# A change to a kernel

A Trainium2 kernel in Tile. Each change is traced through the code before it is run; then its result is given, and at the end why.

## The inputs

From the reference program:

~~~python
D_MODEL = 1024
BATCH = 1
SEQ = 512
DEPTH = 1
D_CONV = 1024
CONV_K = 31
D_RNN = 1280
LRU_HEADS = 16
LRU_BLOCK = D_RNN // LRU_HEADS
LRU_CONV_K = 4
LRU_C = 8.0
D_FF = ((int(math.ceil(8 * D_MODEL / 3)) + 255) // 256) * 256
IN_SPLITS = (2 * D_CONV, D_RNN, D_RNN, D_MODEL, D_MODEL)
D_IN = sum(IN_SPLITS)
EPS = 1e-6
D_FF_2 = 2816
N_MOD = 9
GLA_HEADS = 4
GLA_DK = D_MODEL // 2
GLA_DV = D_MODEL
GLA_HK = GLA_DK // GLA_HEADS
GLA_HV = GLA_DV // GLA_HEADS
GLA_RANK = 16
GLA_TAU = 16.0
GLA_CHUNK = 64
FOX_HEADS = 16
FOX_HD = D_MODEL // FOX_HEADS
FOX_W = FOX_HEADS * FOX_HD
Q_BLOCK = 128
SPLITS = (GLA_DK, GLA_DK, GLA_DV, GLA_RANK, GLA_DV, FOX_W, FOX_W, FOX_W, FOX_HEADS, D_MODEL, D_MODEL)
IN_COLS = 2 * GLA_DK + 2 * GLA_DV + GLA_RANK + 3 * FOX_W + FOX_HEADS + 2 * D_MODEL
_drawn_inputs = setup_inputs
def setup_inputs(seed=0):
    out = dict(first_inputs(seed))
    for name, value in second_inputs(seed + 1).items():
        if name != "x":
            out[name + "_2"] = value
    return out
def setup_inputs(seed=0):
    import zlib
    import numpy as np
    out = dict(_drawn_inputs(seed))
    spreads = {}
    factors = {'norm1_g': 4.742,
     'b_in': 2.683,
     'conv_dw_b': 10.443,
     'conv_ln_g': 28.54,
     'conv_ln_b': 29.64,
     'conv_b_out': 20.989,
     'lru_conv_b': 3.307,
     'lru_ba': 29.467,
     'lru_bx': 25.29,
     'norm2_g': 11.569,
     'norm_f_g': 2.668,
     'g_post_2': 3.064,
     'b_a_2': 4.912,
     'b_f_2': 52.408,
     'g_gla_2': 64.879,
     'w_pb_2': 4.3}
    for name, (base, spread) in spreads.items():
        noise = np.random.default_rng([zlib.crc32(name.encode()), seed]).standard_normal(out[name].shape)
        drawn = base * np.exp(spread * noise) if base else spread * noise
        out[name] = __import__('jax').numpy.asarray(drawn.astype(out[name].dtype))
    for name, factor in factors.items():
        out[name] = (out[name] * factor).astype(out[name].dtype)
    return out
~~~

## The kernel

This version passes the check below. Parts that the changes do not touch are left out, as marked.

~~~python
from collections import deque
from contextlib import ExitStack
import numpy as np
import concourse.bass as bass
import concourse.tile as tile
from concourse import mybir
from concourse.masks import make_identity
F32 = mybir.dt.float32
F32R = mybir.dt.float32r
BF16 = mybir.dt.bfloat16
U8 = mybir.dt.uint8
I32 = mybir.dt.int32
# ... lines 13 to 15 left out
P = 128
T = 512
D = 1024
KT = D // P
NFF = 2816 // P
NRNN = 1280 // P
EPS = 1e-6
FULL = (0, T)
HALVES = ((0, T // 2), (T // 2, T))
# ... lines 25 to 30 left out
COL = {}
_n = 0
for _name, _w in _COLS:
    COL[_name] = _n
    _n += _w
NCOL = _n
LRU_PAIRS = [
    [k for k in range(5) if any(
        h * 80 < (m + 1) * P and (h + 1) * 80 > m * P and h * 80 < (k + 1) * P and (h + 1) * 80 > k * P
        for h in range(8))]
    for m in range(5)
]
def build(tc, I, O, dbg=None):
    nc = tc.nc
    ctx = ExitStack()
    PS = bass.MemoryType.PSUM
    cp = ctx.enter_context(tc.tile_pool(name="cp", bufs=1))
    wp = ctx.enter_context(tc.tile_pool(name="wp", bufs=1))
# ... lines 49 to 57 stand in the diff
        return f"{s}_{uid[0]}"
    def at(dt=F32, n="a"):
        return ap.tile([P, T], dt, tag="a", bufs=NA, name=nm(n))
    def small(w=4, n="s", dt=F32):
        return sp.tile([P, 8], dt, tag="s", bufs=24, name=nm(n))[:, :w]
    def pmm():
        return pp.tile([P, T], F32, tag="mm", bufs=3, name=nm("mm"))
    def pax():
        return pp.tile([P, T], F32, tag="ax", bufs=5, name=nm("ax"))
    act = nc.scalar.activation
    V = nc.vector
    G = nc.gpsimd
    mm = nc.tensor.matmul
# ... lines 71 to 80 left out
    def add(units, fn, own=0.0, frac=1.0):
        us = sum(u[2] * u[3] / P * (0.647 * frac - 0.143) for u in units if u[0] == "w")
        steps.append((units, fn, us - own))
    def wunits(name, m, ktiles, cut):
        out, k = [], 0
        for c in cut:
            out.append(("w", I[name][m][:, k:k + c, :], c, P, (name, m, k)))
            k += c
        assert k == ktiles
        return out
    def split(src, hi, lo, eng=None):
        act(hi, src, AF.Copy)
        (eng or V).tensor_tensor(lo, src, hi, ALU.subtract)
    def mm3(out, whi, wlo, xh, xl, start, stop):
        mm(out, whi, xh, start=start, stop=False)
        mm(out, whi, xl, start=False, stop=False)
        mm(out, wlo, xh, start=False, stop=stop)
    def gemm(out, W, rhs, r=FULL, k0=0, K=None, M=P):
        K = len(rhs) if K is None else K
        k = k0
# ... lines 101 to 107 stand in the diff
    NEXT = object()
    def later(us, fn):
        bg.append((us, fn))
    def runbg(us):
        credit[0] = min(credit[0] + us, 8.0)
        while bg and (bg[0] is NEXT or credit[0] >= 0.5 * bg[0][0]):
            it = bg.popleft()
            if it is NEXT:
# ... lines 116 to 120 left out
    def flush(W=None):
# ... lines 122 to 127 left out
    def defer(n, fn):
        deferred.append((now[0] + n, fn))
# ... lines 130 to 132 left out
        for _, fn in due:
# ... lines 134 to 145 left out
        for _ in range(3):
# ... lines 147 to 161 left out
    def rms_diag(acc, r, scale=1.0 / D):
# ... lines 163 to 168 left out
    def rms_rows(acc, r, scale=1.0 / D):
        return bcast2(rms_diag(acc, r, scale), (r[1] - r[0]) // P)
    def sumsq(acc, src, r, first, scale=1.0, eng=None):
# ... lines 172 to 178 left out
    def pairs(n):
        return [(at(F32R, "hi"), at(F32R, "lo")) for _ in range(n)]
    def rs(t, r):
        return t[:, r[0]:r[1]]
# ... lines 183 to 198 left out
        act(e, e, AF.Exp, scale=-1.0)
# ... lines 200 to 219 left out
    ada = {"n": 0}
    def ada_step():
        n = ada["n"]
        if n >= 72:
            return
        ada["n"] += 1
        def fn(W):
            w = W[0][:, 0]
            if n == 0:
                ada["c"] = crow
                nc.gpsimd.dma_start(crow, I["c_2"].partition_broadcast(P))
                act(crow, crow, AF.Silu)
            V.scalar_tensor_tensor(w, w, 1.0, crow, ALU.mult, ALU.mult, accum_out=mods[:, n:n + 1])
        add([("raw", I["w_ada"][n], 1, D)], fn, own=1.2)
# ... lines 234 to 236 left out
    H = {}
# ... lines 238 to 257 left out
    def glu_step(m):
        st = {}
# ... lines 260 to 264 left out
        def fg(W):
            pg = pmm()
# ... lines 267 to 272 left out
                def f():
                    if d0 == 0:
                        cv["p"] = [pax(), pax()]
                    for d in range(d0, d1):
                        w = dcol["hdw"][:, m * 31 + 30 - d:m * 31 + 31 - d]
                        acc = cv["p"][d % 2]
                        delay(acc, u, d, w, col("conv_dw_b", m), first=d < 2)
                return f
            def total():
                CV[m] = at(n="cv")
                act(CV[m], cv["p"][0], AF.Copy)
# ... lines 284 to 288 left out
        add(wunits("w_in", m, KT, [8]), fa)
        add(wunits("w_in", 8 + m, KT, [8]), fg, own=0.6)
    def conv_sum(m):
        if m == 1:
            H["cs"] = at(n="lnm")
            G.tensor_tensor(H["cs"], CV[0], CV[1], ALU.add)
        elif m > 1:
            G.tensor_tensor(H["cs"], H["cs"], CV[m], ALU.add)
    XB = [None] * NRNN
    XBP = [None] * NRNN
    def rx_step(j):
        def fn(W):
            pz = pmm()
            gemm(pz, W, H["h"])
            z, xb = at(n="rx"), at(n="xb")
            act(z, pz, AF.Identity, bias=col("b_in", 16 + j))
            for d in range(4):
                delay(xb, z, d, col("lru_conv_w", j * 4 + 3 - d), col("lru_conv_b", j))
            XB[j] = xb
            def parts():
                XBP[j] = (at(F32R, "xbh"), at(F32R, "xbl"))
                split(xb, *XBP[j])
            defer(2, parts)
        add(wunits("w_in", 16 + j, KT, [8]), fn, own=2.7)
    GT = {}
    def gate_step(g, m):
        j = g * 5 + m
        ks = LRU_PAIRS[m]
        def fn(W):
            (hi, lo, kc), = W
            n = len(ks)
            for q, nmq in ((0, "hba"), (1, "hbx")):
# ... lines 321 to 327 stand in the diff
            r, ith = GT[0, j], GT[1, j]
            tt = at(n="tt")
            act(tt, r, AF.Tanh, bias=pdec[:, j:j + 1], scale=pdec[:, j:j + 1])
            act(r, r, AF.Exp, bias=ndec[:, j:j + 1], scale=ndec[:, j:j + 1])
            a2 = at(n="a2")
            act(a2, r, AF.Square)
            V.scalar_tensor_tensor(tt, a2, 1.0, tt, ALU.add, ALU.mult)
            V.scalar_tensor_tensor(XB[j], ith, 1.0, XB[j], ALU.add, ALU.mult)
            GT[2, j] = tt
        kc = 2 * len(ks)
        add([("w", I[f"lru_w{m}"][g], kc, P)], fn, own=1.2)
    def scan_step(g):
        def fn(W):
            for m in range(5):
                j = g * 5 + m
                act(GT[2, j], GT[2, j], AF.Sqrt, scale=0.25)
            for m in range(5):
                j = g * 5 + m
                V.tensor_tensor(XB[j], XB[j], GT[2, j], ALU.mult)
                V.tensor_tensor_scan(XB[j], GT[0, j], XB[j], 0.0, ALU.mult, ALU.add)
        add([], fn, own=6.0)
    HB = [None] * NRNN
    def rg_step(j):
        def fn(W):
            pz = pmm()
            gemm(pz, W, H["h"])
            ge = at(n="ge")
            act(ge, pz, AF.Gelu_apprx_tanh, bias=col("b_in", 26 + j))
            V.tensor_tensor(ge, ge, XB[j], ALU.mult)
            HB[j] = (at(F32R, "hbh"), at(F32R, "hbl"))
            split(ge, *HB[j])
# ... lines 359 to 365 left out
    def yb_step(m):
        st = {}
        def fz(W):
            pz = pmm()
            gemm(pz, W, H["h"])
            th = at(n="thb")
            act(th, pz, AF.Tanh, bias=dcol["hb_in"][:, 44 + m:45 + m], scale=0.5)
            st["th"] = th
        def fy(W):
            py = pmm()
            gemm(py, W, HB)
            V.scalar_tensor_tensor(st["th"], st["th"], 1.0, py, ALU.add, ALU.mult)
            YB[m] = st["th"]
        add(wunits("w_in", 44 + m, KT, [8]), fz)
        add(wunits("lru_w_out", m, NRNN, [5, 5]), fy, own=0.6)
        if m >= 4:
            ada_step()
    U2 = []
    def ln_mean():
        pc = pax()
        rstat(pc, [H["cs"]], FULL)
# ... lines 387 to 390 left out
    def ln_var(m):
        V.tensor_tensor(CV[m], CV[m], H["mean"], ALU.subtract)
        sumsq(H["lnv"], CV[m], FULL, m == 0)
    def ln_rstd():
        H["lnr"] = rms_rows(H["lnv"], FULL)
    def ln_out(m):
        V.tensor_tensor(CV[m], CV[m], H["lnr"], ALU.mult)
        act(CV[m], CV[m], AF.Silu, bias=col("conv_ln_b", m), scale=col("conv_ln_g", m))
# ... lines 399 to 411 left out
    M1, TA = [], [None] * KT
    def ga_step(m):
        def fn(W):
            pz = pmm()
            gemm(pz, W, H["h"])
            TA[m] = at(n="tha")
            act(TA[m], pz, AF.Tanh, bias=dcol["hb_in"][:, 36 + m:37 + m], scale=0.5)
        add(wunits("w_in", 36 + m, KT, [8]), fn)
        ada_step()
    def ya_step(m):
        def fn(W):
            py = pmm()
            gemm(py, W, U2)
            y = at(n="ya")
            act(y, py, AF.Identity, bias=col("conv_b_out", m))
            V.scalar_tensor_tensor(y, TA[m], 1.0, y, ALU.add, ALU.mult)
            V.tensor_tensor(y, y, YB[m], ALU.add)
            hi, lo = at(F32R, "m1h"), at(F32R, "m1l")
            act(hi, y, AF.Copy, scale=0.5)
            V.scalar_tensor_tensor(lo, y, 0.5, hi, ALU.mult, ALU.subtract)
            M1.append((hi, lo))
        add(wunits("conv_w_out", m, KT, [8]), fn, own=1.8)
        ada_step()
# ... lines 435 to 441 left out
    def frac(r):
        return (r[1] - r[0]) / T
    def product(name, src, cuts, done, ms, r, own, back=False, between=None):
        st = {}
        K = sum(cuts)
        todo = []
        k0 = 0
        for c in cuts:
            todo += [(m, k0, c) for m in ms]
            k0 += c
        if back:
            todo.reverse()
        count = {m: 0 for m in ms}
        for m, k0, c in todo:
            count[m] += 1
            n = count[m]
            def fn(W, m=m, k0=k0, c=c, n=n):
                if n == 1:
                    st[m] = pmm()
# ... lines 461 to 467 stand in the diff
            add([("w", I[name][m][:, k0:k0 + c, :], c, P, (name, m, k0))], fn, frac=frac(r),
                own=own if n == len(cuts) else 0.0)
            if between:
                between()
    def boundary(name, src, cuts, done, nfull, epi, first_half=None, between=None):
        for m in range(nfull):
            product(name, src, cuts, done, [m], FULL, 0.6, between=between)
        last = list(range(nfull, KT))
        product(name, src, cuts, done, last, HALVES[0], 0.34)
        add([], lambda W: bg.extend(epi(HALVES[0])))
        product(name, src, cuts, done, last, HALVES[1], 0.34, back=True)
        add([], flush)
        add([], lambda W: bg.extend(epi(HALVES[1])))
        if first_half:
            first_half(HALVES[0])
        add([], flush)
    def acc_sumsq(key, src, m, r, scale=1.0):
        if key not in H:
# ... lines 486 to 490 left out
        sumsq(H[key], src, r, first, scale=scale)
# ... lines 492 to 496 left out
            def f():
                ts = []
                for m in range(m0, m0 + 4):
                    t = at(n="ht")
                    pre(m, rs(t, r), R[0])
                    ts.append(t)
                for m in range(m0, m0 + 4):
                    post_split(m, rs(ts[m - m0], r), r)
# ... lines 505 to 507 left out
    def post_split(m, t, r):
        h, l = H["h"][m]
        h, l = rs(h, r), rs(l, r)
        if SH[0] is None:
            split(t, h, l)
        else:
            sh = SH[0](m)
            act(h, t, AF.Identity, bias=sh)
            V.scalar_tensor_tensor(l, t, sh, h, ALU.add, ALU.subtract)
    def n2_half(r):
# ... lines 518 to 524 stand in the diff
        def end():
            if r[1] == T:
                del H["acc"]
                SH[0] = lambda m: mods[:, m:m + 1]
        return [(1.3, f0)] + normed(r, R, pre) + [(0.0, end)]
    CUT22 = [8, 7, 7]
    NH = 6
    NF = 4
    def ffn_pair(u, PF, j, r, back=False, between=None):
        st = {}
        def fin():
            s = rs(st["s"], r)
            V.tensor_tensor(s, s, rs(st["u"], r), ALU.mult)
# ... lines 538 to 541 left out
        def fg(W):
            pg = pmm()
# ... lines 544 to 559 left out
    def ffn_first(u, PF):
        def f(r):
            for j in range(NH):
                ffn_pair(u, PF, j, r) if r[0] == 0 else ffn_pair(u, PF, NH - 1 - j, r, True)
        return f
    def ffn_rest(u, PF, between=None):
        ffn_first(u, PF)(HALVES[1])
        for j in range(NH, NFF):
            ffn_pair(u, PF, j, FULL, between=between)
    PF1, PF2, PF3 = [], [], []
    u1 = lambda j: wunits("ffn_w1", j, KT, [8]) + wunits("ffn_w3", j, KT, [8])
    u2 = lambda j: wunits("w_gu1", j, KT, [8]) + wunits("w_gu1", NFF + j, KT, [8])
    u3 = lambda j: wunits("w_gu2", j, KT, [8]) + wunits("w_gu2", NFF + j, KT, [8])
    boundary("w_mix_out", M1, [8], mix_done, 0, n2_half, ffn_first(u1, PF1))
    def ada_between():
        ada_step()
        ada["h"] = ada.get("h", 0) + 1
        if ada["h"] % 4 == 0:
            ada_step()
    ffn_rest(u1, PF1, ada_between)
    def mods_done(W):
        V.tensor_tensor(mods, mods, col("b_ada_2", 0, 72), ALU.add)
        for i in range(3):
            c = slice(8 * i, 8 * i + 8)
# ... lines 584 to 588 left out
    def ffn1_done(ps, m, r):
        V.tensor_tensor(rs(X[m], r), rs(X[m], r), ps, ALU.add)
        acc_sumsq("acc", rs(X[m], r), m, r)
        acc_sumsq("acc2", rs(X[m], r), m, r, scale=col("norm_f_g", m))
    def nf_half(r):
# ... lines 594 to 600 stand in the diff
            a, b = small(nt), small(nt)
            V.tensor_scalar(a, pc[:, :nt], 1.0 / D, EPS, ALU.mult, ALU.add)
            r1 = rsqrt(a, nt)
            V.scalar_tensor_tensor(b, pc[:, nt:2 * nt], 1.0 / D, r1, ALU.mult, ALU.mult)
            V.tensor_tensor(b, b, r1, ALU.mult)
            V.tensor_scalar(b, b, EPS, None, ALU.add)
            r2 = rsqrt(b, nt)
            V.tensor_tensor(r2, r2, r1, ALU.mult)
            R[0] = bcast(r2, nt)
            R1[0] = bcast(r1, nt)
        def pre(m, t, R):
            V.scalar_tensor_tensor(t, rs(X[m], r), gfp[:, m:m + 1], R, ALU.mult, ALU.mult)
# ... lines 613 to 618 left out
    def ada_rest():
        ada_step()
        if ada["n"] == 72 and "end" not in ada:
            ada["end"] = True
            add([], mods_done)
    boundary("ffn_w2", PF1, CUT22, ffn1_done, NF, nf_half, ffn_first(u2, PF2), ada_rest)
    assert "end" in ada
    def y_done(i, ps, m, r):
        if "Y" not in H:
            H["Y"] = [None] * KT
        if H["Y"][m] is None:
# ... lines 630 to 636 stand in the diff
            nt = (r[1] - r[0]) // P
            def f0():
                Ry[0] = rms_diag(H["accy"], r)
            def upd(m0):
                def f():
                    for m in range(m0, m0 + 2):
                        y, x = rs(Y[m], r), rs(X[m], r)
                        V.tensor_tensor(y, y, Ry[0], ALU.mult)
                        V.tensor_tensor(x, x, y, ALU.add)
                        if last:
                            nc.sync.dma_start(O["out"][m][:, r[0]:r[1]], x)
                        else:
                            acc_sumsq("accx", x, m, r)
# ... lines 650 to 656 stand in the diff
                Ry[0] = bcast2(Ry[0], nt)
            def f3():
                R[0] = bcast2(R[0], nt)
            def pre(m, t, R):
                V.scalar_tensor_tensor(t, rs(X[m], r), gp[:, 8 * (i + 1) + m:8 * (i + 1) + m + 1], R,
                                       ALU.mult, ALU.mult)
            def end():
                if r[1] == T:
                    del H["accy"], H["Y"]
                    H.pop("accx", None)
            out = [(1.3, f0), (0.0, f1)] + [(1.5, upd(m)) for m in range(0, KT, 2)]
            if not last:
# ... lines 669 to 672 left out
    HK, HV, HD = 128, 256, 64
# ... lines 674 to 702 left out
    Q, K_, LA, S = [None] * 4, [None] * 4, [None] * 4, {}
    VA, VB, OA, RW = [[], []], [[], []], [], {}
    QH, KH, PR, PTT, OB = {}, {}, {}, {}, [None] * KT
    def small_half(r):
        def fn(W):
            ps = pmm()
            gemm(ps[0:48, r[0]:r[1]], W, H["h"], r, M=48)
            if "al" not in S:
                S["al"], S["fz"] = at(n="al"), at(n="fz")
            act(S["al"][0:16, r[0]:r[1]], ps[0:16, r[0]:r[1]], AF.Copy)
# ... lines 713 to 720 stand in the diff
            for e in range(2):
# ... lines 722 to 744 stand in the diff
        for m in range(KT):
            nc.sync.dma_start(xd[m], X[m])
            X[m] = None
    def x_in(W):
        for m in range(KT):
            X[m] = at(n="x")
            nc.sync.dma_start(X[m], xd[m])
    add([], x_out)
    def logsig(z, sl, out):
        e = at(n="ls")
        act(e[sl], z[sl], AF.Abs)
        act(e[sl], e[sl], AF.Exp, scale=-1.0)
        act(e[sl], e[sl], AF.Ln, bias=1.0)
        V.scalar_tensor_tensor(out[sl], z[sl], 0.0, e[sl], ALU.min, ALU.subtract)
    def forget(W):
        fz = S.pop("fz")
        q = slice(32, 48)
        logsig(fz, q, fz)
# ... lines 763 to 771 stand in the diff
        nc.gpsimd.dma_start(w_a2, I["w_a2"])
        for j in range(4):
            ps = pax()
            mm(ps, w_a2[:, j * P:(j + 1) * P], al[0:16], start=True, stop=True)
            z = at(n="la")
            act(z, ps, AF.Identity, bias=col("b_a_2", j))
            LA[j] = z
        for j in range(4):
# ... lines 780 to 793 stand in the diff
        for kp in range(k0, k1):
            def fn(W, kp=kp):
                if kp == 0:
                    st["ps"] = [pax() for _ in range(4)]
                (hi, lo, kc), = W
                for c in range(2):
                    k = 2 * kp + c
                    h, l = H["h"][k]
# ... lines 802 to 810 stand in the diff
                        split(st["ps"][t], *dst[t])
            add([("w", I["w2v"][g, kp], 2, T)], fn, own=2.4 if kp == 3 else 0.0)
    def r_step(j):
        def fn(W):
            ps = pmm()
            gemm(ps, W, H["h"])
            w = at(n="rw")
            act(w, ps, AF.Tanh, scale=0.5)
            V.scalar_tensor_tensor(w, w, 1.0, ps, ALU.add, ALU.mult)
            RW[j] = w
        add(wunits("w2fm", 8 + j, KT, [8]), fn, own=0.6)
    ITAU = 1.0 / 16.0
    def gla_level(h, l):
        def f():
# ... lines 825 to 840 left out
            for j in range(4):
                sl = slice(j * P, (j + 1) * P)
# ... lines 843 to 849 left out
    def gla_diag(h):
        def f():
            ps = pax()
            for j in range(4):
                sl = slice(j * P, (j + 1) * P)
                mm(ps[:, sl], K_[h][:, sl], Q[h][:, sl], start=True, stop=True)
            A3, p3 = (t.rearrange("p (n t) -> p n t", t=P) for t in (S["A", h], ps))
            V.copy_predicated(A3, lmask[:, 6].unsqueeze(1).to_broadcast([P, 4, P]), p3)
        return f
    def gla_off(h):
        def f():
            b, q, k = LA[h], Q[h], K_[h]
            blk = lambda t, j, n=1: t[:, j * P:(j + n) * P]
# ... lines 863 to 881 left out
            A = S.pop(("A", h))
# ... lines 883 to 890 left out
    def gla_out(h):
        def f():
# ... lines 893 to 906 left out
            for i, o in enumerate(os):
                j = 2 * h + i
                V.scalar_tensor_tensor(o, o, col("g_gla_2", j), R, ALU.mult, ALU.mult)
                V.scalar_tensor_tensor(o, o, 0.5, RW.pop(j), ALU.mult, ALU.mult)
                OA.append(o)
# ... lines 912 to 916 left out
    def fox_scores(h):
        q, k = QH.pop(h), KH.pop(h)
        mx, sm = small(4), small(4)
        Pt = [at(n="p") for _ in range(3)]
        dst = [Pt[2][:, 3 * P:], Pt[1][:, 0:2 * P], Pt[2][:, 0:3 * P], Pt[0]]
# ... lines 922 to 928 stand in the diff
        V.reciprocal(sm, sm)
        for i in (3, 2, 1, 0):
            V.tensor_scalar(dst[i], dst[i], sm[:, i:i + 1], None, ALU.mult)
        PR[h] = dst
    def fox_trans(h):
        src = PR.pop(h)
        out = []
        hl = [(at(F32R, "pth"), at(F32R, "ptl")) for _ in range(3)]
        for b, js in enumerate(((0,), (1,), (2, 3))):
            ps = pax()
            o = 0
            for j in js:
                out.append((b, o, 4 - j))
# ... lines 942 to 944 left out
            split(ps[:, :o * P], hl[b][0][:, :o * P], hl[b][1][:, :o * P])
        PTT[h] = [tuple(hl[b][q][:, o * P:(o + n) * P] for q in (0, 1)) for b, o, n in out]
    def fox_out(h):
        pt = PTT.pop(h)
        ps = pax()
        c = slice((h % 8) // 2 * P, (h % 8) // 2 * P + P)
        for j in range(4):
            vh, vl = VB[h // 8][j]
            mm3(ps[:, j * P:], vh[:, c], vl[:, c], *pt[j], j == 0, j == 3)
        if OB[h // 2] is None:
            OB[h // 2] = (at(F32R, "obh"), at(F32R, "obl"))
        q = slice((h % 2) * HD, (h % 2) * HD + HD)
        hi, lo = OB[h // 2]
# ... lines 958 to 969 stand in the diff
        def fn(W):
            ps = pmm()
            gemm(ps, W, H["h"])
            TG[m] = at(n="mg")
            act(TG[m], ps, AF.Tanh, scale=0.5)
        add(wunits("w2fm", wj, KT, [8]), fn)
    def val_b(m):
        def fn(W):
            ps = pmm()
            gemm(ps, W, OB)
            V.scalar_tensor_tensor(TG[m], TG[m], 1.0, ps, ALU.add, ALU.mult)
            T2[m] = TG[m]
        add(wunits("w_pb", m, KT, [8]), fn, own=0.6)
    def val_a(m):
        def fn(W):
            ps = pmm()
            gemm(ps, W, OAP)
            y = TG[m]
            V.scalar_tensor_tensor(y, y, 1.0, ps, ALU.add, ALU.mult)
            V.tensor_tensor(y, y, T2[m], ALU.add)
            hi, lo = at(F32R, "mh"), at(F32R, "ml")
            act(hi, y, AF.Copy, scale=0.5)
            V.scalar_tensor_tensor(lo, y, 0.5, hi, ALU.mult, ALU.subtract)
            MG.append((hi, lo))
        add(wunits("w_pa", m, KT, [8]), fn, own=1.8)
    def side_b(m):
# ... lines 996 to 1013 stand in the diff
    slot(17)
    r_step(2)
    r_step(3)
    push(gla(0) + gla(1))
# ... lines 1018 to 1024 stand in the diff
        r_step(j)
    push(gla(2) + gla(3))
# ... lines 1027 to 1032 left out
    def oa_split(W):
        flush()
        for o in OA:
            OAP.append((at(F32R, "oah"), at(F32R, "oal")))
            split(o, *OAP[-1])
# ... lines 1038 to 1053 stand in the diff
                flat.append((u, key))
        of_step.append(ids)
    last = {}
    for i, ids in enumerate(of_step):
        for n in ids:
            last[n] = i
    staged, ready = {}, {}
    pos = {"d": 0, "p": 0}
    def dma_to(n):
        while pos["d"] < min(n, len(flat)):
            kind, src, kc, w = flat[pos["d"]][0][:4]
            st = wp.tile([P, 8 * P], F32, tag="st", bufs=NST, name=nm("st"))
            st = st[:, :kc * w].rearrange("p (k c) -> p k c", c=w)
            nc.sync.dma_start(st, src)
            staged[pos["d"]] = st
            pos["d"] += 1
    def prep_one(step):
        n = pos["p"]
        kind, src, kc, w = flat[n][0][:4]
        dma_to(n + 1)
        st = staged.pop(n)
# ... lines 1075 to 1088 stand in the diff
            on_pool.update(n for n in ids if n % 3 != 2)
    top = 0
    for i, (units, fn, slack) in enumerate(steps):
        ids = of_step[i]
        top = max([top] + [n + 1 for n in ids])
        while pos["p"] < top:
            prep_one(i)
        while pos["p"] < min(len(flat), top + LA_P) and (flat[pos["p"]][0][0] == "raw" or live(i) < NHI):
            prep_one(i)
        dma_to(pos["p"] + LA_D)
        if ids:
            now[0] += 1
            run_deferred(now[0])
        fn([ready[n] for n in ids])
# ... lines 1103 to 1107 left out
def pack(inputs):
    f = {k: np.asarray(v) for k, v in inputs.items()}
    A = {}
# ... lines 1111 to 1132 left out
    for dst, src in (("w_in", "w_in"), ("conv_w_out", "conv_w_out"), ("lru_w_out", "lru_w_out"),
                     ("w_mix_out", "w_mix_out"), ("ffn_w1", "ffn_w1"), ("ffn_w3", "ffn_w3"), ("ffn_w2", "ffn_w2"),
                     ("w_gu1", "w_gu1_2"), ("w_dn1", "w_dn1_2"), ("w_gu2", "w_gu2_2"), ("w_dn2", "w_dn2_2"),
                     ("w_pa", "w_pa_2"), ("w_pb", "w_pb_2"), ("w_out", "w_out_2")):
        A[dst] = blocks(f[src][0])
    w2 = f["w_in_2"][0]
    seg = lambda a, n: w2[:, a:a + n]
    A["w2fm"] = blocks(np.concatenate([seg(0, 512), seg(512, 512), seg(2064, 1024), seg(3088, 1024), seg(4112, 1024),
                                       seg(6176, 1024), seg(7200, 1024)], axis=1))
    sm = np.concatenate([seg(2048, 16), np.zeros((D, 16), np.float32), seg(6160, 16)], axis=1)
    A["w2sm"] = np.ascontiguousarray(sm.reshape(KT, P, 48).transpose(1, 0, 2))
    wv = np.concatenate([seg(1024, 1024), seg(5136, 1024)], axis=1)
    A["w2v"] = np.ascontiguousarray(wv.reshape(4, 2, P, 4, T).transpose(3, 0, 2, 1, 4))
    A["w_ada"] = np.ascontiguousarray(f["w_ada_2"][0].T.reshape(72, P, 1, D))
    A["c_2"] = np.ascontiguousarray(f["c_2"].reshape(1, D))
    A["w_a2"] = np.ascontiguousarray(f["w_a2_2"][0])
    for m in range(5):
        ks = LRU_PAIRS[m]
        a = np.zeros((2, P, 2 * len(ks), P), np.float32)
        for g in range(2):
            for q, name in enumerate(("lru_wa", "lru_wx")):
                for h in range(8):
                    blk = f[name][0, g * 8 + h]
                    c0, c1 = max(h * 80, m * P), min((h + 1) * 80, (m + 1) * P)
                    if c0 >= c1:
                        continue
                    for i, k in enumerate(ks):
                        r0, r1 = max(h * 80, k * P), min((h + 1) * 80, (k + 1) * P)
                        if r0 < r1:
                            a[g, r0 - k * P:r1 - k * P, q * len(ks) + i, c0 - m * P:c1 - m * P] =                                 blk[r0 - h * 80:r1 - h * 80, c0 - h * 80:c1 - h * 80]
        A[f"lru_w{m}"] = a
    return A
def kernel(**inputs):
    import concourse.bacc as bacc
    from concourse.bass_utils import run_bass_kernel_spmd
    arrays = pack(inputs)
    nc = bacc.Bacc("TRN2", target_bir_lowering=False, num_devices=1)
    I = {n: nc.dram_tensor(n, a.shape, mybir.dt.from_np(a.dtype), kind="ExternalInput").ap()
         for n, a in arrays.items()}
    out = nc.dram_tensor("out", (KT, P, T), F32, kind="ExternalOutput").ap()
    with tile.TileContext(nc) as tc:
        build(tc, I, {"out": out})
    r = run_bass_kernel_spmd(nc, [arrays], core_ids=[0])
    o = np.asarray(r.results[0]["out"]).reshape(D, T)
    return np.ascontiguousarray(o.T).reshape(1, T, D)
~~~

## The check

Each version is built for the chip and then run in the instruction-level simulator with its race detector on. The run must end, and the outputs must be finite and agree with the reference within bounds. A version can fail by a data race, a semaphore race, a deadlock, NaN or inf, wrong values, a read of memory that it has not written, or a refusal by the build. The simulator fills memory that was never written with NaN and refuses most reads of bytes that still belong to an earlier tile. Tile gives a tile its slot at its first write; tiles of one tag take their slots in the order in which the code first writes them, while other ready work may be reordered; a deadlock over slots is found when the kernel is built. The race detector takes semaphore waits and drains, with what follows from them, as order. Queue order serves between TensorE's matmuls and transposes, except in the row-tile case below; on another engine it does not order a compute instruction's write after an earlier compute instruction's read, whatever the distance. It also counts as data races, when nothing orders them, two engines on one PSUM bank and 32-partition quadrant, reads included; two matmuls from different row tiles of one tiling mode into one bank and quadrant; and two Pool instructions in which different Q7 cores both read or both write the same 16 partitions, the cores being counted from each operand's start partition. A wait on an engine's compute instruction covers its earlier compute instructions. Most reads of SBUF or PSUM bytes last written under another tensor's name are refused, padding included.

## Change 1, to the kernel above

~~~diff
--- before.py
+++ after.py
@@ -49,9 +49,10 @@
     sp = ctx.enter_context(tc.tile_pool(name="sp", bufs=1))
     ap = ctx.enter_context(tc.tile_pool(name="ap", bufs=1))
     pp = ctx.enter_context(tc.tile_pool(name="pp", bufs=1, space=PS))
-    NA = 71
-    NST, NHI, NLO = 5, 4, 4
+    NA = 67
+    NST, NHI, NLO = 5, 5, 5
     LA_D, LA_P = 4, 3
+    NKEEP = {"w_mix_out": 3, "w_out": 3, "ffn_w2": 2}
     uid = [0]
     def nm(s):
         uid[0] += 1
@@ -101,7 +102,7 @@
         for hi, lo, kc in W:
             for c in range(kc):
                 h, l = rhs[k]
-                mm3(out, hi[:, c, :M], lo[:, c, :M], h[:, r[0]:r[1]], l[:, r[0]:r[1]], k == 0, k == K - 1)
+                mm3(out, hi[c][:, :M], lo[c][:, :M], h[:, r[0]:r[1]], l[:, r[0]:r[1]], k == 0, k == K - 1)
                 k += 1
     bg = deque()
     credit = [0.0]
@@ -321,7 +322,7 @@
                 pg = pmm()
                 for i, k in enumerate(ks):
                     c = q * n + i
-                    mm3(pg, hi[:, c], lo[:, c], *XBP[g * 5 + k], i == 0, i == n - 1)
+                    mm3(pg, hi[c], lo[c], *XBP[g * 5 + k], i == 0, i == n - 1)
                 th = at(n="gt")
                 act(th, pg, AF.Tanh, bias=dcol[nmq][:, j:j + 1], scale=0.5)
                 GT[q, j] = th
@@ -461,7 +462,7 @@
                 (hi, lo, _), = W
                 for k in range(c):
                     h, l = src[k0 + k]
-                    mm3(rs(st[m], r), hi[:, k], lo[:, k], rs(h, r), rs(l, r), n == 1 and k == 0,
+                    mm3(rs(st[m], r), hi[k], lo[k], rs(h, r), rs(l, r), n == 1 and k == 0,
                         n == len(cuts) and k == c - 1)
                 if n == len(cuts):
                     done(rs(st[m], r), m, r)
@@ -518,7 +519,7 @@
         R = [None]
         def f0():
             if r[0] == 0:
-                H["h"] = pairs(KT)
+                H["h"] = M1
             R[0] = rms_rows(H["acc"], r)
         def pre(m, t, R):
             V.scalar_tensor_tensor(t, rs(X[m], r), col("norm2_g", m), R, ALU.mult, ALU.mult)
@@ -594,7 +595,7 @@
         R, R1 = [None], [None]
         def f0():
             if r[0] == 0:
-                H["h"] = pairs(KT)
+                H["h"] = PF1[:KT]
             nt = (r[1] - r[0]) // P
             pc = pax()
             rstat(pc, [H["acc"], H["acc2"]], r)
@@ -630,7 +631,7 @@
             H["Y"][m] = at(n="y")
         act(rs(H["Y"][m], r), ps, AF.Copy, scale=gq[:, 8 * i + m:8 * i + m + 1])
         acc_sumsq("accy", ps, m, r)
-    def post_half(i, last=False):
+    def post_half(i, src, last=False):
         def epi(r):
             Y = H["Y"]
             Ry, R = [None], [None]
@@ -650,7 +651,7 @@
                 return f
             def f2():
                 if r[0] == 0:
-                    H["h"] = pairs(KT)
+                    H["h"] = src[:KT]
                     SH[0] = lambda m: mods[:, 24 * (i + 1) + m:24 * (i + 1) + m + 1]
                 R[0] = rms_diag(H["accx"], r)
             def f1():
@@ -713,8 +714,9 @@
             act(S["fz"][32:48, r[0]:r[1]], ps[32:48, r[0]:r[1]], AF.Identity, bias=col("b_f_2")[32:48])
         add([("w", I["w2sm"], 8, 48, "w2sm")], fn, frac=frac(r) * 2.6)
     def fox_row(h):
-        G.dma_start(KH[h][HD:HD + 1], S["F"][32 + h:33 + h])
-    def fox_qk(h2, isq, r=FULL, row=True):
+        for t, F in zip(KH[h], S["F"]):
+            G.dma_start(t[HD:HD + 1], F[32 + h:33 + h])
+    def fox_qk(h2, isq, r=FULL):
         def fn(W):
             ps = pmm()
             gemm(rs(ps, r), W, H["h"], r)
@@ -722,23 +724,37 @@
                 h = 2 * h2 + e
                 L = QH if isq else KH
                 if h not in L:
-                    L[h] = at(n="qh" if isq else "kh")
+                    L[h] = (at(F32R, "qh" if isq else "kh"), at(F32R, "ql" if isq else "kl"))
                     if isq:
-                        G.memset(L[h][HD:HD + 1], 1.0)
-                act(L[h][0:HD, r[0]:r[1]], ps[e * HD:(e + 1) * HD, r[0]:r[1]], AF.Copy,
-                    scale=HD ** -0.5 if isq else 1.0)
-                if not isq and row:
+                        G.memset(L[h][0][HD:HD + 1].bitcast(F32), 1.0)
+                hi, lo = (t[0:HD, r[0]:r[1]] for t in L[h])
+                pe = ps[e * HD:(e + 1) * HD, r[0]:r[1]]
+                if isq:
+                    act(hi, pe, AF.Copy, scale=HD ** -0.5)
+                    V.scalar_tensor_tensor(lo, pe, HD ** -0.5, hi, ALU.mult, ALU.subtract)
+                else:
+                    split(pe, hi, lo)
+                if not isq:
                     fox_row(h)
-        add(wunits("w2fm", (16 if isq else 24) + h2, KT, [8]), fn, frac=frac(r))
-    NPRE = 3
+        add(wunits("w2fm", (16 if isq else 24) + h2, KT, [8]), fn, frac=frac(r), own=1.2 * frac(r))
+    NPRE, NQA = 1, 4
     def mix_first(r):
         todo = [lambda: small_half(r)]
-        for j in range(NPRE):
+        for j in range(NQA):
             for isq in (True, False):
-                todo.append(lambda j=j, isq=isq: fox_qk(j, isq, r, False))
+                todo.append(lambda j=j, isq=isq: qa_step(j, isq, r))
         for f in todo if r[0] == 0 else todo[::-1]:
             f()
-    boundary("w_dn1", PF2, CUT22, lambda *a: y_done(0, *a), NF, post_half(0), mix_first)
+    def qa_step(j, isq, r=FULL):
+        def fn(W):
+            ps = pmm()
+            gemm(rs(ps, r), W, H["h"], r)
+            L = Q if isq else K_
+            if L[j] is None:
+                L[j] = at(n="qk")
+            act(rs(L[j], r), rs(ps, r), AF.Copy, scale=HK ** -0.5 if isq else 1.0)
+        add(wunits("w2fm", j if isq else 4 + j, KT, [8]), fn, frac=frac(r))
+    boundary("w_dn1", PF2, CUT22, lambda *a: y_done(0, *a), NF, post_half(0, PF2), mix_first)
     mix_first(HALVES[1])
     xd = ctx.enter_context(tc.tile_pool(name="xd", bufs=1, space=bass.MemoryType.DRAM)).tile([KT, P, T], F32, name="xd")
     def x_out(W):
@@ -763,9 +779,8 @@
         F = at(n="F")
         V.tensor_tensor_scan(F[q], ones[q, 0:1].to_broadcast([16, T]), fz[q], 0.0, ALU.mult, ALU.add)
         V.tensor_scalar(F[q], F[q], -1.0, None, ALU.mult)
-        S["F"] = F
-        for h in range(2 * NPRE):
-            fox_row(h)
+        S["F"] = at(F32R, "Fh"), at(F32R, "Fl")
+        split(F[q], S["F"][0][q], S["F"][1][q])
     def decays(W):
         al = S.pop("al")
         w_a2 = at(n="w_a2")[0:16]
@@ -780,14 +795,6 @@
             logsig(LA[j], slice(0, P), LA[j])
             V.tensor_tensor_scan(LA[j], reset, LA[j], 0.0, ALU.mult, ALU.add)
     add([], forget)
-    def qa_step(j, isq):
-        def fn(W):
-            ps = pmm()
-            gemm(ps, W, H["h"])
-            L = Q if isq else K_
-            L[j] = at(n="qk")
-            act(L[j], ps, AF.Copy, scale=HK ** -0.5 if isq else 1.0)
-        add(wunits("w2fm", j if isq else 4 + j, KT, [8]), fn)
     VST = {}
     def v_steps(g, dst, k0=0, k1=4):
         st = VST.setdefault(g, {})
@@ -802,9 +809,9 @@
                     for t in range(4):
                         sl = slice(t * P, (t + 1) * P)
                         o = st["ps"][t]
-                        mm(o, h[:, sl], hi[:, c], start=k == 0, stop=False)
-                        mm(o, l[:, sl], hi[:, c], start=False, stop=False)
-                        mm(o, h[:, sl], lo[:, c], start=False, stop=k == 7)
+                        mm(o, h[:, sl], hi[c], start=k == 0, stop=False)
+                        mm(o, l[:, sl], hi[c], start=False, stop=False)
+                        mm(o, h[:, sl], lo[c], start=False, stop=k == 7)
                 if kp == 3:
                     for t in range(4):
                         dst.append((at(F32R, "vh"), at(F32R, "vl")))
@@ -922,7 +929,10 @@
         for i in (3, 2, 1, 0):
             n = (i + 1) * P
             ps = pax()
-            mm(ps[:, :n], q[0:HD + 1, i * P:(i + 1) * P], k[0:HD + 1, :n], start=True, stop=False)
+            c = slice(i * P, (i + 1) * P)
+            mm(ps[:, :n], q[0][0:HD + 1, c], k[0][0:HD + 1, :n], start=True, stop=False)
+            mm(ps[:, :n], q[0][0:HD + 1, c], k[1][0:HD + 1, :n], start=False, stop=False)
+            mm(ps[:, :n], q[1][0:HD, c], k[0][0:HD, :n], start=False, stop=False)
             mm(ps[:, i * P:n], identb, maskb, start=False, stop=True)
             V.tensor_reduce(mx[:, i:i + 1], ps[:, :n], axis=AX.X, op=ALU.max, negate=True)
             act(dst[i], ps[:, :n], AF.Exp, bias=mx[:, i:i + 1], accum_out=sm[:, i:i + 1])
@@ -958,12 +968,12 @@
         split(ps[q], hi[q], lo[q])
     def slot(n):
         def fn(W):
+            if n < 16:
+                fox_scores(n)
             if 0 <= n - 2 < 16:
                 fox_out(n - 2)
             if 0 <= n - 1 < 16:
                 fox_trans(n - 1)
-            if n < 16:
-                fox_scores(n)
         add([], fn, own=5.0 if n < 16 else 2.0)
     TG, T2, MG, OAP = [None] * KT, [None] * KT, [], []
     def gate(wj, m):
@@ -996,18 +1006,20 @@
         gate(40 + m, m)
         val_b(m)
     v_steps(2, VB[0])
+    for j in range(NPRE):
+        fox_qk(j, True)
+        fox_qk(j, False)
     fill = []
     for j in range(NPRE, KT):
         fill += [lambda j=j: fox_qk(j, True), lambda j=j: fox_qk(j, False)]
-    fill += [lambda: v_steps(3, VB[1])]
-    for j in range(2):
-        fill += [lambda j=j: qa_step(j, True), lambda j=j: qa_step(j, False)]
+    fill.insert(9, lambda: v_steps(3, VB[1]))
     fill += [lambda: r_step(0), lambda: r_step(1)]
     for n in range(16):
         fill.pop(0)()
         slot(n)
     add([], decays)
-    fill.pop(0)()
+    for f in fill:
+        f()
     v_steps(0, VA[0], 0, 2)
     slot(16)
     v_steps(0, VA[0], 2, 4)
@@ -1018,7 +1030,7 @@
     for m in range(4):
         side_b(m)
     v_steps(1, VA[1])
-    for j in range(2, 4):
+    for j in range(NQA, 4):
         qa_step(j, True)
         qa_step(j, False)
     for j in range(4, 8):
@@ -1038,16 +1050,19 @@
     add([], oa_split)
     for m in range(KT):
         val_a(m)
-    boundary("w_out", MG, [8], lambda *a: y_done(1, *a), 0, post_half(1), ffn_first(u3, PF3))
+    boundary("w_out", MG, [8], lambda *a: y_done(1, *a), 0, post_half(1, MG), ffn_first(u3, PF3))
     ffn_rest(u3, PF3)
-    boundary("w_dn2", PF3, CUT22, lambda *a: y_done(2, *a), NF, post_half(2, last=True))
-    flat, of_step = [], []
+    boundary("w_dn2", PF3, CUT22, lambda *a: y_done(2, *a), NF, post_half(2, PF3, last=True))
+    flat, of_step, kept = [], [], set()
     for units, _, _ in steps:
         ids = []
         for u in units:
             key = u[4] if len(u) > 4 else None
-            near = [i for i in range(max(0, len(flat) - NHI), len(flat)) if key and flat[i][1] == key]
-            if near:
+            near = [i for i in range(max(0, len(flat) - 16), len(flat)) if key and flat[i][1] == key]
+            if near and (near[-1] in kept or near[-1] >= len(flat) - NHI):
+                ids.append(near[-1])
+            elif near and len([k for k in kept if k > len(flat) - 24]) < NKEEP.get(key[0], 0):
+                kept.add(near[-1])
                 ids.append(near[-1])
             else:
                 ids.append(len(flat))
@@ -1075,14 +1090,25 @@
         if kind == "raw":
             ready[n] = st
         else:
-            hi = wp.tile([P, 8 * P], F32R, tag="whi", bufs=NHI, name=nm("whi"))
-            lo = wp.tile([P, 8 * P], F32R, tag="wlo", bufs=NLO, name=nm("wlo"))
-            hi, lo = (t[:, :kc * w].rearrange("p (k c) -> p k c", c=w) for t in (hi, lo))
-            split(st, hi, lo, G if n in on_pool else None)
-            ready[n] = (hi, lo, kc)
+            his, los = [], []
+            if n in kept:
+                for c in range(0, kc, T // w):
+                    e = min(kc, c + T // w)
+                    hi, lo = (at(F32R, t)[:, :(e - c) * w].rearrange("p (k c) -> p k c", c=w) for t in ("khi", "klo"))
+                    split(st[:, c:e], hi, lo)
+                    his += [hi[:, k] for k in range(e - c)]
+                    los += [lo[:, k] for k in range(e - c)]
+            else:
+                hi = wp.tile([P, 8 * P], F32R, tag="whi", bufs=NHI, name=nm("whi"))
+                lo = wp.tile([P, 8 * P], F32R, tag="wlo", bufs=NLO, name=nm("wlo"))
+                hi, lo = (t[:, :kc * w].rearrange("p (k c) -> p k c", c=w) for t in (hi, lo))
+                split(st, hi, lo, G if n in on_pool else None)
+                his += [hi[:, k] for k in range(kc)]
+                los += [lo[:, k] for k in range(kc)]
+            ready[n] = (his, los, kc)
         pos["p"] += 1
     def live(step):
-        return sum(1 for n, v in ready.items() if isinstance(v, tuple) and last[n] >= step)
+        return sum(1 for n, v in ready.items() if isinstance(v, tuple) and n not in kept and last[n] >= step)
     on_pool = set()
     for i, ids in enumerate(of_step):
         if pool_steps[0] <= i < pool_steps[1]:
~~~

### Trace

1. Hunks in order.
- NA 71→67, NHI and NLO 4→5, new NKEEP.
- `gemm`, `gate_step`, `product` and `v_steps` index `hi[c]` as lists.
- `n2_half`, `nf_half` and `post_half` reuse M1, PF1[:8] and `src[:8]` as `H["h"]`.
- `QH`/`KH` become F32R pairs; F is a pair; `fox_row` issues two DMAs.
- `qa_step` moves into `mix_first`, by halves.
- `fox_scores` gets three F32R matmuls plus the mask; `slot` runs scores first.
- The fill list is rearranged.
- Weight planning gains `kept`; `prep_one` puts kept weights into tag "a".

2. Space. One more `whi` and one more `wlo` add 2 × 4096 bytes per partition. Four fewer "a" tiles remove 4 × 2048. The net change is 0 bytes.

3. List weights. `his` has kc entries, each `[P, w]`. `hi[c][:, :M]` with w=48 and M=48 fits; `hi[c]` in `v_steps` is `[P, 512]`. A kept unit with kc=7 and w=128 makes chunks 0:4 and 4:7, of 512 and 384 columns, inside a `[P, 512]` tile. The values match the old slices.

4. Does `H["h"] = M1` overwrite data still needed? `epi(HALVES[0])` enters `bg` after the half-0 product steps, and `post_split` writes columns 0:256. The half-1 product reads `rs(h, r)`, columns 256:512. Columns 256:512 are rewritten by `epi(HALVES[1])`, queued after half 1 and a flush. For PF1 and PF2 the four FULL products also come earlier. Tile turns these write-after-read pairs into waits. `src[:KT]` is evaluated in `f2`, when PF2 is full.

5. Plan for w_mix_out: units a..a+7 forward, then 7..0. With len = a+8, a+7..a+3 satisfy `>= len(flat) - NHI`; a+2, a+1, a+0 enter `kept` (limit 3). Five whi live, none over. For ffn_w2: a..a+11, reuse of a+11..a+7, a+6 and a+5 kept, a+4..a reloaded. `live` excludes kept units, so lookahead stays within 5.

6. Four open `pmm` tiles over 3 slots in ffn_w2: m=7 waits for m=4, which needs a+4 and a+8. Held whi are a+3 and a+7, leaving room for a+8; then a+3 releases. Reversed, m=4 waits for m=7, which needs the reload of a+3; a+8 and the a+4 reload hold two of five slots. No cycle appears.

7. Does tag "a" run out around ffn? X 8 + h 16 + PF 44 = 68 > 67. At pair 21, 66 are held with PF up to 20, plus s21 = 67. The next tile waits for h, whose last reads are TensorE matmuls needing only PSUM and weights. They can go ahead, so h's 16 slots come back. In ffn_w2: 44 + 8 + 8 kept + 2 sums = 62, plus 4 `ht`, is 66; any hidden temporary waits on work already able to run. The bodies of `bcast` and `sumsq` are left out.

8. Fill order. Indices 0..8 are fox_qk 1T,1F,...,5T; 9 is `v_steps(3)`; 10 is 5F; 11..14 are 6T,6F,7T,7F; 15 is r_step(0). Slot 10 needs head 10: 5F is popped just before it. Slots 12 and 14 likewise. `fox_out(8)` at slot 10 finds VB[1]. Sixteen pops leave one entry for the final loop.

9. "a" tiles at `v_steps(3)`: h 16, Q/K 8, VB[0] 8, VB[1] 8, al 1, F 2 = 43; OB 8; heads 9 plus QH 10,11 = 8; P of head 8, 3; PTT of head 7, 6. That is 68, one over. Is it a cycle? The last `vl` waits while holding one `ax` bank. The other four banks take all four score groups of head 9, because scores now come first; these need no "a" tile. They release QH[9] and KH[9], 4 tiles: `vl` fits and 64 remain. Three `Pt` tiles give 67. Then `fox_out(7)` frees PTT and VB[0]. It closes exactly, with no spare tile.

10. Other slots. Slot 8: 35 + 6 + 12 + 3 + 6 = 62, P8 gives 65, OB[3] gives 67. Slot 12: 35 + 10 + 8 + 3 + 6 + 3 = 65, then OB 67, less freed q/k. Slot 13: 35 + 12 + 8 + 3 + 6 + 3 = 67. These fit. `v_steps(0, VA[0], 2, 4)`: 16+8+4+16+8+6+2+8 = 68; the last `vl` waits for `fox_out(15)`, which needs a free `ax` bank and an existing OB[7]. It can run.

11. gla(0): h 16, Q/K 8, LA 4, OB 16, VA 8, RW 4 = 56, leaving 11 for temporaries and TG. The bodies that decide this are left out.

12. Score operands. Row 64 of q hi is 1.0 from `G.memset`; k hi and k lo row 64 come from `fox_row`, after `forget` split rows 32:48 of F. Lo of q is read only at `q[1][0:HD, c]`, against `k[0][0:HD, :n]`, so its unwritten row 64 stays unread. hi·hi + hi·lo + lo·hi keeps the previous precision. The float32r DMA counts as a cast, which the Trainium skill's DMA page allows only from GpSimd; `G.dma_start` is that.

13. Engine rules. `V.scalar_tensor_tensor(lo, pe, ..., hi, ...)` has one PSUM input and one SBUF input, within the VectorE limit in the Trainium skill's PSUM page. lo waits on hi, so ScalarE and VectorE do not overlap there; Tile orders the next head's same-bank access. The K=64 matmul starts at row 0, and the K=65 and K=128 ones use the full array, so no second row tile of one mode writes that bank.

14. `qa_step` in halves: each tile gets columns 0:256 and then 256:512 before use. It is defined before `boundary` calls `mix_first`; `range(NQA, 4)` is empty. `L[j] is None` protects the second half.

15. Weighing. No printed line yields a stale read, an unordered access or wrong arithmetic. The riskiest spot is the "a" budget at `v_steps(3)`; the hidden gla temporaries are the residual deadlock risk. A pass is forecast.

Verdict before the run: it passes the check (chance of passing: 72 in 100).

### Result

The version deadlocked.

~~~text
DeadlockException: Deadlock detected!
Tile eq_2457_14627 (needed by I-14629, InstActivation from kernel.py::875) is waiting for a slot of tag 'a' of pool 'ap' (bufs=67); all of that tag's slots are held by A_2410_14357, la_2273_13567, la_2275_13571, la_2277_13575, mg_2338_13931, mg_2350_14010, mg_2365_14111, mg_2393_14260, oa_2396_14276, oa_2398_14292, obh_1882_11867, obh_1938_12109, obh_1994_12351, obh_2050_12593, obh_2122_12934, obh_2178_13176, obh_2234_13418, obh_2298_13712, obl_1883_11868, obl_1939_12110, obl_1995_12352, obl_2051_12594, obl_2123_12935, obl_2179_13177, obl_2235_13419, obl_2299_13713, pfh_1243_7605, pfh_1254_767 [cut]
Tile mm_2497_14836 (needed by I-14837, InstMatmult from kernel.py::96) is waiting for a slot of tag 'mm' of pool 'pp' (bufs=3); all of that tag's slots are held by mm_2470_14671, mm_2487_14768, mm_2492_14802.
Tile whi_2512_14945 (needed by I-14947, InstActivation from kernel.py::93) is waiting for a slot of tag 'whi' of pool 'wp' (bufs=5); all of that tag's slots are held by whi_2467_14665, whi_2484_14762, whi_2489_14796, whi_2494_14830, whi_2504_14889.
Tile st_2523_15006 (needed by I-15007, InstDMACopy from kernel.py::1082) is waiting for a slot of tag 'st' of pool 'wp' (bufs=5); all of that tag's slots are held by st_2486_14766, st_2491_14800, st_2496_14834, st_2506_14893, st_2514_14949.
If the tiles on a line above must be live at the same time, raise bufs= for their tag or give some of them another tag.
  line 1199, in kernel: with tile.TileContext(nc) as tc:
~~~

## Trying a fix

`eq_2457` (failing-file line 875, in `gla_off`) finds all 67 "a" slots held; the cut list shows head 1's `A_2410`, three `la`, four `mg`, two `oa` and sixteen OB tiles. With h 16, Q/K 6, both VA sets 16 and three `rw`, the recount is 67. `v_steps(1, VA[1])` writes eight tiles before gla(1) has released VA[0]. The mm, whi and st lines follow from `r_step` tiles queued behind `eq`. `NA = 67` set it off. The repair must finish the queued heads before more long-lived tiles arrive. Side gates 4 to 7 beside gla(2) repeat the slip: 58 residents grow to 62. Two flushes mend both without taking space back from the weights.

~~~diff
--- before.py
+++ after.py
@@ -1030,4 +1030,5 @@
     for m in range(4):
         side_b(m)
+    add([], flush)
     v_steps(1, VA[1])
     for j in range(NQA, 4):
@@ -1037,4 +1038,5 @@
         r_step(j)
     push(gla(2) + gla(3))
+    add([], flush)
     for m in range(4, KT):
         side_b(m)
~~~

Before `v_steps(1, VA[1])` gla(1) now meets 57 residents, leaving 10 slots, where gla(0) got through with about 60. gla(2) meets 58, leaving 9, and the later side gates then find VA, Q/K and LA released. The flushes change emission order, not arithmetic. The risk is in left-out bodies: temporaries above nine, a `flush` that does not drain everything, or a later tight place that this deadlock hid. Chance of passing: 77 in 100.

The patched version passed the check.

The run confirms that the two flushes together remove the deadlock; neither hunk was run alone, and the patched version was not run on a chip. The patch cures the fault, giving up some overlap of background GLA work with foreground steps. "`NA = 67` set it off" is incomplete: `NQA` at 4 adds four tiles. "must finish" is too strong: the message itself names more `bufs` or another tag, and no such repair was tried. That side gates 4 to 7 "repeat the slip" is not shown: 62 residents leave five of 67 slots, and the GLA bodies that set the number of temporaries are left out.

## Why change 1 failed

The message gives the rule: tiles of one tag that must live together need that many `bufs`. Two lines of the change meet here: one takes four slots from tag `a`, and `NQA` at 4 moves the `qa_step` calls for heads 2 and 3 into `mix_first`. Before it, those Q/K tiles came only after `v_steps(1, VA[1])`, which left the earlier GLA heads room.

On a chip. The build stops while the instructions are being ordered, so no program exists and nothing reaches a chip.

The trace in hindsight. Step 11 stopped short. Its "VA 8" and its total of 56, "leaving 11 for temporaries and TG", hold for gla(0) at the push, but it made no sum for gla(1). `push(gla(0) + gla(1))` is followed by `side_b(m)` for four m and then `v_steps(1, VA[1])`. Four TG tiles and eight more VA tiles bring the printed long-lived set to 68 if no head has retired, over the limit before any temporary. In the reported stall head 0 had retired: two `oa` stand in place of two Q/K, one `la` and two `rw`, and `r_step(4)` has added one `rw`, so the set is 66, and `A_2410` takes the last slot.

The same sum before the change has only four Q/K tiles and gives 64 of 71. Step 14 saw that `range(NQA, 4)` is empty and rightly checked the column halves, the definition order and the `L[j] is None` guard, but not that four tiles now live longer.

Step 15 ranked `v_steps(3)` as the riskiest spot. The reported stall is at the later GLA work, which step 15 left as a residual risk. The first flush is meant to drain heads 0 and 1 before `v_steps(1, VA[1])`; the body of `flush` is left out. The forecast of a pass was wrong.

To carry over. When a change shrinks a shared tag or makes its tiles live longer, as by moving producers earlier, re-add the long-lived tiles at every later phase, including foreground tiles allocated while pushed background work is still unfinished, and then add that work's temporaries.
